# A change to a kernel

A Trainium2 kernel in Tile for eight cores. Each change is traced through the code before it is run; then its result is given, and at the end why.

## The inputs

From the reference program:

~~~python
D_MODEL = 2048
BATCH = 1
SEQ = 256
DEPTH = 2
HEAD_DIM = 64
SGU_WIDTH = D_MODEL // 2
N_SGU_HEADS = SGU_WIDTH // HEAD_DIM
SGU_HEAD_DIM = SGU_WIDTH // N_SGU_HEADS
CHUNK = 128
ATTN_WIDTH = D_MODEL - SGU_WIDTH
N_Q_HEADS = ATTN_WIDTH // HEAD_DIM
N_KV_HEADS = 4
GROUP = N_Q_HEADS // N_KV_HEADS
WINDOW = 128
BLOCK = 128
NUM_BUCKETS = 32
MAX_DISTANCE = 128
IN_WIDTH = 2 * SGU_WIDTH + N_Q_HEADS * HEAD_DIM + 2 * N_KV_HEADS * HEAD_DIM
D_FF = -(-8 * D_MODEL // (3 * 256)) * 256
EPS = 1e-6
NEG_INF = -1e30
kernel_name = "hybrid_sgu_swa_sink_trunk"
_drawn_inputs = setup_float32
def setup_float32(seed: int = 0) -> dict:
    key = jax.random.key(0)
    ks = jax.random.split(key, 20)
    f32 = jnp.float32
    nrm = lambda k, shape, sc: jax.random.normal(k, shape, f32) * sc
    gain = lambda k, shape: 1.0 + 0.02 * jax.random.normal(k, shape, f32)
    return {
        "x": jax.random.normal(ks[0], (BATCH, SEQ, D_MODEL), f32),
        "rel_bias": nrm(ks[1], (NUM_BUCKETS, N_Q_HEADS), 0.1),
        "norm1_g": gain(ks[2], (DEPTH, D_MODEL)),
        "w_in": nrm(ks[3], (DEPTH, D_MODEL, IN_WIDTH), D_MODEL ** -0.5),
        "sgu_norm_g": gain(ks[4], (DEPTH, N_SGU_HEADS, SGU_HEAD_DIM)),
        "sgu_w": nrm(ks[5], (DEPTH, N_SGU_HEADS, CHUNK, CHUNK), CHUNK ** -0.5),
        "sgu_b": gain(ks[6], (DEPTH, N_SGU_HEADS, CHUNK)),
        "q_norm_g": gain(ks[7], (DEPTH, HEAD_DIM)),
        "k_norm_g": gain(ks[8], (DEPTH, HEAD_DIM)),
        "sinks": nrm(ks[9], (DEPTH, N_Q_HEADS), 0.5),
        "out_norm_a": gain(ks[10], (DEPTH, SGU_WIDTH)),
        "out_norm_b": gain(ks[11], (DEPTH, ATTN_WIDTH)),
        "w_out": nrm(ks[12], (DEPTH, D_MODEL, D_MODEL), D_MODEL ** -0.5),
        "norm2_g": gain(ks[13], (DEPTH, D_MODEL)),
        "w_gate": nrm(ks[14], (DEPTH, D_MODEL, D_FF), D_MODEL ** -0.5),
        "w_up": nrm(ks[15], (DEPTH, D_MODEL, D_FF), D_MODEL ** -0.5),
        "w_down": nrm(ks[16], (DEPTH, D_FF, D_MODEL), D_FF ** -0.5),
    }
def setup_float32(seed=0):
    import zlib
    import numpy as np
    out = dict(_drawn_inputs(seed))
    spreads = {}
    factors = {'sgu_norm_g': 7.437,
     'sgu_b': 4.959,
     'q_norm_g': 4.72,
     'k_norm_g': 4.646,
     'out_norm_a': 3.962,
     'out_norm_b': 3.755,
     'norm2_g': 3.852,
     'sinks': 5.55}
    for name, (base, spread) in spreads.items():
        noise = np.random.default_rng([zlib.crc32(name.encode()), seed]).standard_normal(out[name].shape)
        drawn = base * np.exp(spread * noise) if base else spread * noise
        out[name] = __import__('jax').numpy.asarray(drawn.astype(out[name].dtype))
    for name, factor in factors.items():
        out[name] = (out[name] * factor).astype(out[name].dtype)
    return out
def setup_inputs():
    return {k: jnp.asarray(v).astype(jnp.bfloat16) for k, v in setup_float32(0).items()}
~~~

## The kernel

This version passes the check below.

~~~python
import math
import ml_dtypes
import numpy as np
import concourse.bass as bass
from concourse import mybir
BF = mybir.dt.bfloat16
F32 = mybir.dt.float32
F16 = mybir.dt.float16
I32 = mybir.dt.int32
ACT = mybir.ActivationFunctionType
ALU = mybir.AluOpType
AX = mybir.AxisListType
NCORE = 8
D = 2048
KC = 16
DEPTH = 2
FF = 704
FG = ((0, 384), (384, 320))
EPS = 1e-6
NEG = -1e30
GRP = [list(range(8))]
RS_K, RS_M, RS_A, RS_B = 0.5904024839401245, 1594403072.0, -2.0283148808302176, 1.8489747711995892
def input_shard_spec():
    ax = ("core_a", "core_b", "hbm")
    return {
        "rel_bias": (None, ax),
        "sgu_norm_g": (None, ax, None),
        "sgu_w": (None, ax, None, None),
        "sgu_b": (None, ax, None),
        "sinks": (None, ax),
        "out_norm_a": (None, ax),
        "out_norm_b": (None, ax),
        "w_out": (None, None, ax),
        "norm2_g": (None, ax),
        "w_gate": (None, None, ax),
        "w_up": (None, None, ax),
        "w_down": (None, ax, None),
    }
def _bucket(n):
    n = np.maximum(n, 0)
    nf = np.maximum(n, 1).astype(np.float32)
    large = 16 + (np.log(nf / np.float32(16)) / np.float32(math.log(8.0)) * np.float32(16)).astype(np.int32)
    return np.where(n < 16, n, np.minimum(large, 31))
def _onehot():
    oh = np.zeros((33, 384), np.float32)
    oh[32, :] = NEG
    for i in range(128, 256):
        oh[32, i] = 0.0
        oh[int(_bucket(np.array([255 - i]))[0]), i] = 1.0
    return oh.astype(ml_dtypes.bfloat16)
def kernel(tc, ins, outs):
    nc = tc.nc
    x_in, out = ins["x"], outs[0]
    bf = ml_dtypes.bfloat16
    c_ident = nc.inline_tensor(np.eye(128, dtype=np.float32).astype(bf), name="c_ident")
    c_anti = nc.inline_tensor(np.eye(128, dtype=np.float32)[::-1].copy().astype(bf), name="c_anti")
    c_mask = nc.inline_tensor(np.triu(np.ones((128, 128), np.float32)).astype(bf), name="c_mask")
    c_oh = nc.inline_tensor(_onehot(), name="c_oh")
    scr = nc.dram_tensor("rb_scr", [2, 384], BF)
    pid = nc.sync.partition_id()
    gpid = nc.gpsimd.partition_id()
    import contextlib
    with contextlib.ExitStack() as st:
        const = st.enter_context(tc.sbuf_pool(name="const", bufs=1))
        wp = st.enter_context(tc.sbuf_pool(name="wp", bufs=1))
        sb = st.enter_context(tc.sbuf_pool(name="sb", bufs=1))
        pz = st.enter_context(tc.psum_pool(name="pz", bufs=1))
        ptp = st.enter_context(tc.psum_pool(name="ptp", bufs=2))
        pde = st.enter_context(tc.psum_pool(name="pde", bufs=4))
        xin = []
        for b in range(2):
            xt = const.tile([128, D], BF, name=f"xin{b}")
            xin.append(xt)
        xres = [const.tile([128, 256], F32, name=f"xres{b}") for b in range(2)]
        xown = [const.tile([128, 256], BF, name=f"xown{b}") for b in range(2)]
        win = [wp.tile([128, KC, 512], BF, name=f"win{l}") for l in range(1)] * 2
        wo = [wp.tile([128, KC, 256], BF, name=f"wo{l}") for l in range(1)] * 2
        wg1 = wp.tile([128, KC, 320], BF, name="wg_1")
        wu1 = wp.tile([128, KC, 320], BF, name="wu_1")
        wg = [[wp.tile([128, KC, 384], BF, name=f"wg{l}_0"), wg1] for l in range(2)]
        wu = [[wp.tile([128, KC, 384], BF, name=f"wu{l}_0"), wu1] for l in range(2)]
        wd = [wp.tile([128, 6, D], BF, name="wd")] * 2
        kvo = (pid // 2) * 64
        loads = []
        def wdma(out, in_, depth=4):
            d = nc.sync.dma_start(out=out, in_=in_)
            if depth and len(loads) >= depth:
                tc.add_manual_dep(
                    d.ins, loads[-depth].ins.name,
                    mybir.DependencyInfo(mybir.DependencyClass.Sync, mybir.DependencyReason.DATA),
                    reason="bounded prefetch",
                )
            loads.append(d)
        def load_win(l, part, depth=5):
            w = ins["w_in"][l]
            for q in range(4):
                cs = slice(4 * q, 4 * q + 4)
                rows_ = w[512 * q : 512 * q + 512, :]
                rows_ = rows_.rearrange("(c p) n -> p c n", p=128)
                pieces = (
                    ((0, pid * 128 + 2048, 128), (128, kvo + 3072, 64), (192, kvo + 3328, 64)),
                    ((256, pid * 128, 128), (384, pid * 128 + 1024, 128)),
                )[part]
                for dst, off, n in pieces:
                    wdma(win[l][:, cs, dst : dst + n], rows_[:, :, bass.ds(off, n)], depth)
        def load_wo(l, depth=5):
            w = ins["w_out"][l].rearrange("(c p) n -> p c n", p=128)
            for q in range(4):
                cs = slice(4 * q, 4 * q + 4)
                wdma(wo[l][:, cs, :], w[:, cs, :], depth)
        def load_gu(l, groups=(0, 1)):
            for g in groups:
                o, n = FG[g]
                for w, t in (("w_gate", wg), ("w_up", wu)):
                    src = ins[w][l].rearrange("(c p) n -> p c n", p=128)
                    for q in range(8):
                        cs = slice(2 * q, 2 * q + 2)
                        wdma(t[l][g][:, cs, :], src[:, cs, o : o + n])
        def load_wd(l):
            if l == 0:
                nc.gpsimd.memset(wd[l][64:128, 5, :], 0.0)
            for k in range(6):
                n = 128 if k < 5 else 64
                for hf in range(2):
                    wdma(
                        wd[l][0:n, k, 1024 * hf : 1024 * hf + 1024],
                        ins["w_down"][l][128 * k : 128 * k + n, 1024 * hf : 1024 * hf + 1024],
                    )
        nc.scalar.preload_act_table(ACT.Gelu)
        def load_x(b):
            for hf in range(2):
                nc.sync.dma_start(
                    out=xin[b][:, 1024 * hf : 1024 * hf + 1024],
                    in_=x_in[0, 128 * b : 128 * b + 128, 1024 * hf : 1024 * hf + 1024],
                )
        load_x(0)
        load_win(0, 0, 0)
        load_x(1)
        load_win(0, 1, 0)
        sw = const.tile([128, 4, 128], BF, name="sw")
        mask = const.tile([128, 128], BF, name="mask")
        gs = const.tile([128, 4, 64], BF, name="gs")
        nc.sync.dma_start(out=sw[:], in_=ins["sgu_w"][:, :, :, :].rearrange("l h t s -> t (l h) s"))
        nc.sync.dma_start(out=mask[:], in_=c_mask[:, :])
        nc.sync.dma_start(
            out=gs[:].rearrange("p a d -> p (a d)"),
            in_=ins["sgu_norm_g"][:, :, :].rearrange("l h d -> (l h d)").unsqueeze(0).to_broadcast([128, 256]),
        )
        for b in range(2):
            nc.sync.dma_start(out=xown[b][:], in_=x_in[0, 128 * b : 128 * b + 128, bass.ds(pid * 256, 256)])
        load_wo(0, 0)
        load_gu(0)
        ident = const.tile([128, 128], BF, name="ident")
        nc.scalar.dma_start(out=ident[:], in_=c_ident[:, :])
        identh = const.tile([128, 128], F16, name="identh")
        nc.vector.tensor_copy(identh[:], ident[:])
        rows0 = const.tile([16, 128], BF, name="rows0")
        nc.scalar.dma_start(out=rows0[:], in_=ins["norm1_g"][0].rearrange("(c p) -> c p", p=128))
        oh = const.tile([33, 384], BF, name="oh")
        nc.gpsimd.dma_start(out=oh[:], in_=c_oh[:, :])
        relb = const.tile([33, 2], BF, name="relb")
        nc.vector.memset(relb[:], 1.0)
        nc.gpsimd.dma_start(out=relb[0:32, :], in_=ins["rel_bias"][:, :])
        rows = const.tile([18, 128], BF, name="rows")
        for h in range(2):
            nc.gpsimd.dma_start(out=rows[10:12, 64 * h : 64 * h + 64], in_=ins["q_norm_g"][:, :])
            nc.gpsimd.dma_start(out=rows[12:14, 64 * h : 64 * h + 64], in_=ins["k_norm_g"][:, :])
        nc.gpsimd.dma_start(
            out=rows[0:2, :], in_=ins["norm1_g"][1, bass.ds(gpid * 256, 256)].rearrange("(c p) -> c p", p=128)
        )
        nc.gpsimd.dma_start(out=rows[2:6, :], in_=ins["norm2_g"][:, :].rearrange("l (c p) -> (l c) p", p=128))
        nc.gpsimd.dma_start(out=rows[6:8, :], in_=ins["out_norm_a"][:, :])
        nc.gpsimd.dma_start(out=rows[8:10, :], in_=ins["out_norm_b"][:, :])
        nc.gpsimd.dma_start(out=rows[14:18, :], in_=ins["sgu_b"][:, :, :].rearrange("l h t -> (l h) t"))
        anti = const.tile([128, 128], BF, name="anti")
        nc.gpsimd.dma_start(out=anti[:], in_=c_anti[:, :])
        snk = const.tile([128, 4], BF, name="snk")
        nc.gpsimd.dma_start(
            out=snk[:], in_=ins["sinks"][:, :].rearrange("l h -> (l h)").unsqueeze(0).to_broadcast([128, 4])
        )
        G = const.tile([128, 34], F32, name="G")
        Gq = const.tile([128, 2, 3], F32, name="Gq")
        gs8 = const.tile([128, 4, 64], F32, name="gs8")
        nsnk = const.tile([128, 4], F32, name="nsnk")
        rbs = const.tile([2, 384], BF, name="rbs")
        T = const.tile([128, 2, 256], BF, name="T")
        wT = const.tile([128, 4, 128], BF, name="wT")
        SQD = math.sqrt(float(D))
        def constants():
            yield "at", 3500
            yield "pe", 16
            pg0 = ptp.tile([128, 16], BF, name="pg0", tag="tp")
            nc.tensor.transpose(pg0[:], rows0[:], ident[0:16, 0:16])
            yield "dve", 90
            nc.vector.tensor_scalar(out=G[:, 0:16], in0=pg0[:], scalar1=SQD, scalar2=None, op0=ALU.mult)
            yield "at", 5600
            yield "pe", 384
            prb = ptp.tile([2, 384], F32, name="prb", tag="tp")
            nc.tensor.matmul(prb[:], lhsT=relb[:], rhs=oh[:], start=True, stop=True)
            yield "act", 1000
            nc.scalar.copy(rbs[:], prb[:])
            nc.scalar.dma_start(out=scr[:, :], in_=rbs[:])
            yield "at", 9300
            yield "act", 400
            nc.scalar.dma_start(out=T[:], in_=bass.AP(scr, 0, [[1, 128], [384, 2], [1, 256]]))
            yield "at", 11000
            yield "pe", 18
            pg = ptp.tile([128, 18], BF, name="pg", tag="tp")
            nc.tensor.transpose(pg[:], rows[:], ident[0:18, 0:18])
            yield "dve", 450
            nc.vector.tensor_copy(G[:, 16:34], pg[:])
            nc.vector.tensor_scalar(out=G[:, 16:22], in0=G[:, 16:22], scalar1=SQD, scalar2=None, op0=ALU.mult)
            nc.vector.tensor_scalar(out=G[:, 22:26], in0=G[:, 22:26], scalar1=32.0, scalar2=None, op0=ALU.mult)
            nc.vector.tensor_scalar(out=G[:, 28:30], in0=G[:, 28:30], scalar1=8.0, scalar2=None, op0=ALU.mult)
            for l in range(2):
                nc.vector.tensor_copy(Gq[:, l, 0:2], G[:, 26 + l : 27 + l].to_broadcast([128, 2]))
                nc.vector.tensor_copy(Gq[:, l, 2:3], G[:, 28 + l : 29 + l])
            nc.vector.tensor_scalar(out=nsnk[:], in0=snk[:], scalar1=-1.0, scalar2=None, op0=ALU.mult)
            yield "set", "G"
            yield "at", 19200
            yield "pe", 512
            pw = ptp.tile([128, 4, 128], BF, name="pw", tag="tp")
            for i in range(4):
                nc.tensor.transpose(pw[:, i, :], sw[:, i, :], ident[:])
            yield "dve", 620
            nc.vector.tensor_tensor(out=wT[:], in0=pw[:], in1=mask[:].unsqueeze(1).to_broadcast([128, 4, 128]), op=ALU.mult)
            nc.gpsimd.tensor_scalar(out=gs8[:], in0=gs[:], scalar1=8.0, scalar2=None, op0=ALU.mult)
            yield "set", "W"
            yield "at", 21500
            for b in range(2):
                nc.gpsimd.tensor_scalar(out=xres[b][:], in0=xown[b][:], scalar1=scl[b][:], scalar2=None, op0=ALU.mult)
            yield "set", "xres"
        qnz = [const.tile([128, 384], F16, name=f"qnz{b}") for b in range(2)]
        hbuf = [const.tile([128, 768], BF, name=f"h{b}") for b in range(2)]
        for b in range(2):
            nc.gpsimd.memset(qnz[b][:], 0.0)
            nc.gpsimd.memset(hbuf[b][:, 704:768], 0.0)
        mixs = [const.tile([128, 260], BF, name=f"mixs{b}") for b in range(2)]
        xs = [const.tile([128, 258], F16, name=f"xs{b}") for b in range(2)]
        part = xin
        rA = [const.tile([128, NCORE, 260], BF, name=f"rA{b}") for b in range(2)]
        rD = [const.tile([128, NCORE, 256], BF, name=f"rD{b}") for b in range(2)]
        rX = [const.tile([128, NCORE, 258], F16, name=f"rX{b}") for b in range(2)]
        fin = [const.tile([128, 256], BF, name=f"fin{b}") for b in range(2)]
        xT0 = [const.tile([128, KC, 128], F16, name=f"xT0_{b}") for b in range(2)]
        rF = [t[:].bitcast(BF).rearrange("p c t -> p (c t)").rearrange("p (r f) -> p r f", r=NCORE) for t in xT0]
        qk = [[const.tile([128, 3, 128], F16, name=f"qk{l}{b}") for b in range(2)] for l in range(2)]
        vb = [[const.tile([128, 64], BF, name=f"vb{l}{b}") for b in range(2)] for l in range(2)]
        def rstd(dst, src, n, eps=None):
            w = src.shape[1]
            xh = sb.tile([128, w], F32, name="nxh", bufs=6)
            y = sb.tile([128, w], F32, name="ny", bufs=4)
            t = sb.tile([128, w], F32, name="nt", bufs=4)
            yield "dve", 80
            nc.vector.tensor_scalar(
                out=xh[:], in0=src, scalar1=float(n * EPS) if eps is None else eps, scalar2=RS_K, op0=ALU.add, op1=ALU.mult
            )
            yield "dve", 70
            nc.vector.tensor_scalar(
                out=y[:].bitcast(I32), in0=xh[:].bitcast(I32), scalar1=-0.5, scalar2=RS_M, op0=ALU.mult, op1=ALU.add
            )
            if w == 1:
                yield "dve", 130
                nc.vector.scalar_tensor_tensor(out=t[:], in0=y[:], scalar=y[:], in1=xh[:], op0=ALU.mult, op1=ALU.mult)
            else:
                yield "dve", 70
                nc.vector.tensor_tensor(out=t[:], in0=y[:], in1=y[:], op=ALU.mult)
                yield "dve", 70
                nc.vector.tensor_tensor(out=t[:], in0=t[:], in1=xh[:], op=ALU.mult)
            yield "dve", 70
            nc.vector.scalar_tensor_tensor(out=xh[:], in0=t[:], scalar=RS_A, in1=t[:], op0=ALU.add, op1=ALU.mult)
            yield "dve", 70
            nc.vector.scalar_tensor_tensor(out=dst, in0=xh[:], scalar=RS_B, in1=y[:], op0=ALU.add, op1=ALU.mult)
        scl = [const.tile([128, 1], F32, name=f"scl{b}") for b in range(2)]
        eps = [const.tile([128, 1], F32, name=f"eps{b}") for b in range(2)]
        def set_eps(b):
            nc.vector.tensor_scalar(
                out=eps[b][:], in0=scl[b][:], scalar1=scl[b][:], scalar2=float(D * EPS), op0=ALU.mult, op1=ALU.mult
            )
        def xstat(b):
            ss = sb.tile([128, 1], F32, name=f"ss{b}", bufs=2)
            v = rX[b][:, :, 256:258].bitcast(F32).rearrange("p r o -> p o r")
            yield "dve", 85
            nc.vector.tensor_reduce(out=ss[:], in_=v, axis=AX.X, op=ALU.add)
            r = sb.tile([128, 1], F32, name=f"r{b}", bufs=2)
            yield from rstd(r[:], ss[:], D, eps=eps[b][:])
            e64 = sb.tile([128, 1], F32, name=f"e64{b}", bufs=2)
            yield "dve", 70
            nc.vector.tensor_scalar(
                out=e64[:], in0=ss[:], scalar1=eps[b][:], scalar2=64 * EPS, op0=ALU.add, op1=ALU.mult
            )
            yield "dve", 70
            nc.vector.tensor_tensor(out=scl[b][:], in0=scl[b][:], in1=r[:], op=ALU.mult)
            nc.gpsimd.tensor_scalar(out=xres[b][:], in0=xres[b][:], scalar1=r[:], scalar2=None, op0=ALU.mult)
            yield "dve", 130
            set_eps(b)
            return r, e64
        st0 = [const.tile([128, 1], F32, name=f"st0_{b}") for b in range(2)]
        hT = [const.tile([128, 6, 128], BF, name=f"hT{b}") for b in range(2)]
        XT_AT = (2800, 11000)
        QKV_AT = [5700, 7400, 8900, 10100]
        UV_AT = [13500, 15300, 16800, 18200]
        EXCH = 3700
        def start(b):
            yield "at", XT_AT[b]
            sh = sb.tile([128, 4], F32, name="sh", bufs=2)
            jk = rD[b][:].rearrange("p r f -> p (r f)")
            def sq_act(i):
                cs = slice(512 * i, 512 * i + 512)
                yield "act", 520
                nc.scalar.activation(jk[:, cs], xin[b][:, cs], ACT.Square, accum_out=sh[:, i : i + 1])
            def sq_dve(i):
                cs = slice(512 * i, 512 * i + 512)
                yield "dve", 600
                nc.vector.scalar_tensor_tensor(
                    out=jk[:, cs], in0=xin[b][:, cs], scalar=1.0, in1=xin[b][:, cs],
                    op0=ALU.mult, op1=ALU.mult, accum_out=sh[:, i : i + 1],
                )
            def second():
                yield "at", XT_AT[b] + 950
                yield from sq_dve(3)
                yield "set", ("sq", b)
            yield "spawn", second()
            yield from sq_act(0)
            yield from sq_act(1)
            yield "at", XT_AT[b] + 950
            yield from sq_act(2)
            yield "wait", ("sq", b)
            yield "dve", 70
            nc.vector.tensor_reduce(out=st0[b][:], in_=sh[:], axis=AX.X, op=ALU.add)
            yield from rstd(scl[b][:], st0[b][:], D)
            dg = [sb.tile([128, 128], BF, name=f"dg{i}", bufs=2) for i in range(2)]
            yield "dve", 100
            nc.vector.tensor_scalar(out=dg[0][:], in0=ident[:], scalar1=scl[b][:], scalar2=None, op0=ALU.mult)
            yield "dve", 130
            nc.vector.scalar_tensor_tensor(
                out=dg[1][:], in0=ident[:], scalar=scl[b][:], in1=dg[0][:], op0=ALU.mult, op1=ALU.subtract
            )
            for q in range(4):
                if b == 1 and q == 2:
                    yield "wait", ("sc", 0, 0)
                yield "pe", 1024
                if b == 0 and q == 2:
                    px = pz.tile([128, 4, 128], F32, name="px", tag="z1")
                elif b == 0 and q == 3:
                    px = pde.tile([128, 4, 128], F32, name="px", tag="de")
                else:
                    px = ptp.tile([128, 4, 128], F32, name="px", tag="tp")
                for i in range(4):
                    c = 4 * q + i
                    for h in range(2):
                        nc.tensor.matmul(
                            px[:, i, :], lhsT=xin[b][:, 128 * c : 128 * c + 128], rhs=dg[h][:], start=(h == 0), stop=(h == 1)
                        )
                yield "spawn", xt_part(b, q, px)
        def xt_part(b, q, px):
            def on_act(i0):
                yield "act", 251 * (4 - i0)
                for i in range(i0, 4):
                    c = 4 * q + i
                    nc.scalar.activation(xT0[b][:, c, :], px[:, i, :], ACT.Copy, scale=G[:, c : c + 1])
            def on_dve(n):
                yield "dve", 150 * n
                nc.vector.tensor_tensor(
                    out=xT0[b][:, 4 * q : 4 * q + n, :],
                    in0=px[:, 0:n, :],
                    in1=G[:, 4 * q : 4 * q + n].unsqueeze(2).to_broadcast([128, n, 128]),
                    op=ALU.mult,
                )
            if q != 1 and (b == 0 or q != 3):
                yield from on_dve(4)
            else:
                yield from on_act(0)
            yield "set", ("xt", b, q)
            if q == 3:
                yield "dve", 130
                set_eps(b)
        def lhs_x(b, l, c):
            if l == 0:
                return xT0[b][:, c, :]
            return rX[b][:, c // 2, (c % 2) * 128 : (c % 2) * 128 + 128]
        def stage_ab(cc, sem, l, b):
            r, e64 = 1.0, None
            rr = {}
            if l:
                def stats():
                    rr["r"], rr["e"] = yield from xstat(b)
                    yield "set", ("r", l, b)
                yield "spawn", stats()
            early = l == 0 and b == 1
            if not early:
                yield "acq", "z"
            zs = [None, None]
            def mm(i, q):
                if zs[i] is None:
                    pool, tag = (pde, "de") if early else (pz, f"z{i}")
                    zs[i] = pool.tile([128, 512], F32, name=f"z{i}", tag=tag)
                for c in range(4 * q, 4 * q + 4):
                    nc.tensor.matmul(
                        zs[i][:, 0:256], lhsT=lhs_x(b, l, c), rhs=win[l][:, c, 256 * i : 256 * i + 256],
                        start=(c == 0), stop=(c == KC - 1),
                    )
            for q in range(4):
                if l == 0:
                    yield "wait", ("xt", b, q)
                    yield "at", QKV_AT[q]
                yield "pe", 4 * 256
                mm(0, q)
            if l:
                yield "wait", ("r", l, b)
                r, e64 = rr["r"][:], rr["e"][:]
            if not early:
                yield "spawn", attention(l, b, zs[0], r, e64)
            for q in range(4):
                if l == 0:
                    yield "at", UV_AT[q]
                yield "pe", 4 * 256
                mm(1, q)
            if b == 1 and l + 1 < DEPTH:
                load_win(l + 1, 0)
                load_win(l + 1, 1)
            if not early:
                yield "rel", "z"
            else:
                yield "spawn", attention(l, b, zs[0], r, e64)
            yield from sgu(l, b, zs[1], r)
            yield "wait", ("attn", l, b)
            mx = mixs[b]
            cc.remote_dma_broadcast_einops(
                rA[b][:].bitcast(F32), mx[:].bitcast(F32), remote_sem=sem, repeat="R p f -> S p R f"
            )
            cc.wait_inc(sem, 16, acquire=[rA[b][:]])
            yield "set", ("mix", l, b)
            yield "d", EXCH
        def attention(l, b, z, r, e64):
            mx = mixs[b]
            stats = mx[:, 256:260].bitcast(F32)
            s3 = sb.tile([128, 3], F32, name="s3", bufs=2)
            j3 = sb.tile([128, 192], BF, name="j3q", bufs=2)
            yield "act", 700
            for h in (2, 0, 1):
                nc.scalar.activation(
                    j3[:, 64 * h : 64 * h + 64], z[:, 64 * h : 64 * h + 64], ACT.Square, accum_out=s3[:, h : h + 1]
                )
            nc.scalar.activation(vb[l][b][:], z[:, 192:256], ACT.Copy, scale=r)
            if l == 0 and b == 0:
                yield "act", 0, "exp"
                nc.scalar.preload_act_table(ACT.Exp)
            r3 = sb.tile([128, 3], F32, name="r3", bufs=2)
            yield from rstd(r3[:], s3[:], 64, eps=e64)
            qn = qnz[b]
            yield "dve", 460
            nc.vector.tensor_tensor(
                out=qn[:, 0:384].rearrange("p (h d) -> p h d", d=192)[:, :, 0:64],
                in0=z[:, 0:128].rearrange("p (h d) -> p h d", d=64),
                in1=r3[:, 0:2].unsqueeze(2).to_broadcast([128, 2, 64]),
                op=ALU.mult,
            )
            nc.vector.tensor_scalar(
                out=qn[:, 256:384].rearrange("p (h d) -> p h d", d=64),
                in0=z[:, 128:192].unsqueeze(1).to_broadcast([128, 2, 64]),
                scalar1=r3[:, 2:3],
                scalar2=None,
                op0=ALU.mult,
            )
            if l == 0:
                yield "wait", "G"
            yield "pe", 384
            tq = ptp.tile([128, 3, 128], F16, name="tq", tag="tp")
            for i in range(3):
                nc.tensor.transpose(tq[:, i, :], qn[:, 128 * i : 128 * i + 128], identh[:])
            yield "dve", 470
            nc.vector.tensor_tensor(
                out=qk[l][b][:], in0=tq[:], in1=Gq[:, l, :].unsqueeze(2).to_broadcast([128, 3, 128]), op=ALU.mult
            )
            yield "set", ("kv", l, b)
            if l == 0 and b == 1:
                yield "wait", ("gelu", 0, 1)
            for j in range(b + 1):
                yield "wait", ("kv", l, j)
            nk = 128 * (b + 1)
            yield "pe", 4 * nk
            sc = ptp.tile([128, 2, 256], F32, name="sc", tag="tp")
            scv = sc[:, :, 0:nk]
            nc.tensor.matmul(scv, lhsT=anti[:], rhs=T[:, :, 256 - nk : 256], start=True, stop=False, skip_group_check=True)
            for h in range(2):
                for j in range(b + 1):
                    nc.tensor.matmul(
                        sc[:, h, 128 * j : 128 * j + 128], lhsT=qk[l][b][:, h, :], rhs=qk[l][j][:, 2, :],
                        start=False, stop=(h == 1 and j == b), skip_group_check=True,
                    )
            yield "set", ("sc", l, b)
            nm = sb.tile([128, 2], F32, name="nm", bufs=2)
            yield "dve", 331 + 267 * b
            nc.vector.tensor_reduce(out=nm[:], in_=scv, axis=AX.X, op=ALU.max, negate=True)
            nm2 = sb.tile([128, 2], F32, name="nm2", bufs=2)
            yield "dve", 71
            nc.vector.tensor_tensor(out=nm2[:], in0=nm[:], in1=nsnk[:, 2 * l : 2 * l + 2], op=ALU.min)
            es = sb.tile([128, 2], F32, name="es", bufs=2)
            den = sb.tile([128, 2], F32, name="den", bufs=2)
            P = sb.tile([128, 2, 256], BF, name="P", bufs=2)
            def sink_part():
                yield "dve", 71
                nc.vector.tensor_tensor(out=es[:], in0=nm2[:], in1=nsnk[:, 2 * l : 2 * l + 2], op=ALU.subtract)
                yield "act", 95, "exp"
                nc.scalar.activation(es[:], es[:], ACT.Exp)
                yield "set", ("exp", l, b)
                yield "wait", ("P", l, b)
                yield "dve", 71
                nc.vector.tensor_tensor(out=rd[:], in0=den[:], in1=es[:], op=ALU.add)
                yield "dve", 81
                nc.vector.reciprocal(rd[:], rd[:])
                yield "set", ("rd", l, b)
            rd = sb.tile([128, 2], F32, name="rd", bufs=2)
            yield "act", 690 + 210 * b, "exp"
            for h in range(2):
                nc.scalar.activation(
                    P[:, h, 0:nk], sc[:, h, 0:nk], ACT.Exp, bias=nm2[:, h : h + 1], accum_out=den[:, h : h + 1]
                )
            yield "set", ("P", l, b)
            yield "spawn", sink_part()
            yield "pe", 256 * (b + 1)
            tp = ptp.tile([128, 2, 2, 128], BF, name="tpP", tag="tp")
            PT = sb.tile([128, 2, 2, 128], BF, name="PT", bufs=2)
            for h in range(2):
                for j in range(b + 1):
                    nc.tensor.transpose(tp[:, h, j, :], P[:, h, 128 * j : 128 * j + 128], ident[:])
            yield "dve", 198 + 133 * b
            nc.vector.tensor_copy(PT[:, :, 0 : b + 1, :], tp[:, :, 0 : b + 1, :])
            yield "pe", 128 * (b + 1)
            pv = ptp.tile([128, 2, 64], F32, name="pv", tag="tp")
            for h in range(2):
                for j in range(b + 1):
                    nc.tensor.matmul(
                        pv[:, h, :], lhsT=PT[:, h, j, :], rhs=vb[l][j][:], start=(j == 0), stop=(j == b)
                    )
            yield "wait", ("rd", l, b)
            ob = sb.tile([128, 2, 64], BF, name="ob", bufs=2)
            yield "dve", 202
            nc.vector.tensor_tensor(out=ob[:], in0=pv[:], in1=rd[:].unsqueeze(2).to_broadcast([128, 2, 64]), op=ALU.mult)
            yield "spawn", norm_part(("sb", l, b), ob, stats[:, 1:2])
            yield "pe", 128
            tb = ptp.tile([128, 128], BF, name="tb", tag="tp")
            nc.tensor.transpose(tb[:], ob[:].rearrange("p h d -> p (h d)"), ident[:])
            yield "dve", 192
            nc.vector.tensor_scalar(
                out=mx[:, 128:256], in0=tb[:], scalar1=G[:, 24 + l : 25 + l], scalar2=None, op0=ALU.mult
            )
            yield "wait", ("sb", l, b)
            yield "set", ("attn", l, b)
        def norm_part(tok, o, dst):
            j1 = sb.tile([128, 128], BF, name="j1", bufs=2)
            yield "act", 300
            nc.scalar.activation(j1[:], o[:].rearrange("p h d -> p (h d)"), ACT.Square, accum_out=dst)
            yield "set", tok
        def sgu(l, b, z, r):
            mx = mixs[b]
            stats = mx[:, 256:260].bitcast(F32)
            if l == 0:
                yield "wait", ("exp", 0, 0)
            uv = sb.tile([128, 256], BF, name=f"uv{b}")
            s2 = sb.tile([128, 2], F32, name="s2", bufs=2)
            j0 = sb.tile([128, 128], BF, name="j0", bufs=2)
            yield "act", 700, "gelu"
            nc.scalar.activation(uv[:, 128:256], z[:, 128:256], ACT.Gelu, scale=r)
            for h in range(2):
                nc.scalar.activation(
                    j0[:, 64 * h : 64 * h + 64], uv[:, 128 + 64 * h : 192 + 64 * h], ACT.Square, accum_out=s2[:, h : h + 1]
                )
            def u_part():
                yield "act", 158, "gelu"
                nc.scalar.activation(uv[:, 0:128], z[:, 0:128], ACT.Gelu, scale=r)
                yield "set", ("gelu", l, b)
            yield "spawn", u_part()
            rv = sb.tile([128, 2], F32, name="rv", bufs=2)
            yield from rstd(rv[:], s2[:], 64)
            if l == 0:
                yield "wait", "W"
            vn = sb.tile([128, 2, 64], BF, name="vn", bufs=2)
            yield "dve", 390
            for h in range(2):
                nc.vector.scalar_tensor_tensor(
                    out=vn[:, h, :], in0=uv[:, 128 + 64 * h : 192 + 64 * h], scalar=rv[:, h : h + 1],
                    in1=gs8[:, 2 * l + h, :], op0=ALU.mult, op1=ALU.mult,
                )
            yield "pe", 128
            pg2 = ptp.tile([128, 128], F32, name="pgate", tag="tp")
            for h in range(2):
                nc.tensor.matmul(pg2[:, 64 * h : 64 * h + 64], lhsT=wT[:, 2 * l + h, :], rhs=vn[:, h, :], start=True, stop=True)
            yield "wait", ("gelu", l, b)
            oa = sb.tile([128, 2, 64], BF, name="oa", bufs=2)
            yield "dve", 390
            for h in range(2):
                nc.vector.scalar_tensor_tensor(
                    out=oa[:, h, :], in0=pg2[:, 64 * h : 64 * h + 64], scalar=G[:, 30 + 2 * l + h : 31 + 2 * l + h],
                    in1=uv[:, 64 * h : 64 * h + 64], op0=ALU.add, op1=ALU.mult,
                )
            yield "spawn", norm_part(("sa", l, b), oa, stats[:, 0:1])
            yield "pe", 128
            ta = ptp.tile([128, 128], BF, name="ta", tag="tp")
            nc.tensor.transpose(ta[:], oa[:].rearrange("p h d -> p (h d)"), ident[:])
            yield "dve", 192
            nc.vector.tensor_scalar(
                out=mx[:, 0:128], in0=ta[:], scalar1=G[:, 22 + l : 23 + l], scalar2=None, op0=ALU.mult
            )
            yield "wait", ("sa", l, b)
        def send_x(cc, sem, b, xb, gcol, then=None):
            def sq_part():
                j3 = sb.tile([128, 256], BF, name="j3", bufs=2)
                yield "act", 400
                nc.scalar.activation(j3[:], xb[:], ACT.Square, accum_out=xs[b][:, 256:258].bitcast(F32))
                yield "set", ("sx", b, gcol)
            yield "spawn", sq_part()
            yield "pe", 256
            tx = ptp.tile([128, 2, 128], F16, name="tx", tag="tp")
            for j in range(2):
                nc.tensor.transpose(tx[:, j, :], xb[:, 128 * j : 128 * j + 128], identh[:])
            yield "dve", 335
            nc.vector.tensor_tensor(
                out=xs[b][:, 0:256].rearrange("p (j t) -> p j t", j=2),
                in0=tx[:],
                in1=G[:, gcol : gcol + 2].unsqueeze(2).to_broadcast([128, 2, 128]),
                op=ALU.mult,
            )
            yield "wait", ("sx", b, gcol)
            cc.remote_dma_broadcast_einops(
                rX[b][:].bitcast(F32), xs[b][:].bitcast(F32), remote_sem=sem, repeat="R p f -> S p R f"
            )
            cc.wait_inc(sem, 16, acquire=[rX[b][:]])
            yield "set", ("x", b, gcol - 18)
            done["x"] = True
            if then:
                yield "dve", 396
                then()
            yield "d", EXCH
        def stage_c(cc, sem, l, b):
            ss = sb.tile([128, 2], F32, name="ssab", bufs=2)
            rab = sb.tile([128, 2], F32, name="rab", bufs=2)
            ras = sb.tile([128, 2], F32, name="ras", bufs=2)
            def stats():
                yield "dve", 85
                nc.vector.tensor_reduce(
                    out=ss[:], in_=rA[b][:, :, 256:260].bitcast(F32).rearrange("p r s -> p s r"), axis=AX.X, op=ALU.add
                )
                yield from rstd(rab[:], ss[:], 1024)
                yield "dve", 70
                nc.vector.tensor_scalar(out=ras[:], in0=rab[:], scalar1=scl[b][:], scalar2=None, op0=ALU.mult)
                yield "set", ("rab", l, b)
            yield "spawn", stats()
            yield "acq", "z"
            ys = [pz.tile([128, 512], F32, name=f"y{i}", tag=f"z{i}") for i in range(2)]
            t2 = sb.tile([128, 256], F32, name="t2", bufs=2)
            def half0():
                yield "wait", ("rab", l, b)
                if l == 0:
                    yield "wait", "xres"
                yield "dve", 396
                nc.vector.scalar_tensor_tensor(
                    out=t2[:], in0=ys[0][:, 0:256], scalar=ras[:, 0:1], in1=xres[b][:], op0=ALU.mult, op1=ALU.add
                )
                yield "set", ("t2", l, b)
            for half in range(2):
                for q in range(2):
                    yield "pe", 4 * 256
                    for c in range(4 * q, 4 * q + 4):
                        nc.tensor.matmul(
                            ys[half][:, 0:256],
                            lhsT=rA[b][:, c, 128 * half : 128 * half + 128],
                            rhs=wo[l][:, 8 * half + c, :],
                            start=(c == 0),
                            stop=(c == 7),
                        )
                if half == 0:
                    yield "spawn", half0()
            if b == 1 and l + 1 < DEPTH:
                load_wo(l + 1)
                load_gu(l + 1, (0,))
            yield "rel", "z"
            yield "wait", ("t2", l, b)
            xb = sb.tile([128, 256], F16, name="xb", bufs=2)
            yield "dve", 396
            nc.vector.scalar_tensor_tensor(
                out=xb[:], in0=ys[1][:, 0:256], scalar=ras[:, 1:2], in1=t2[:], op0=ALU.mult, op1=ALU.add
            )
            yield from send_x(
                cc, sem, b, xb, 18 + 2 * l,
                lambda: nc.vector.scalar_tensor_tensor(
                    out=xres[b][:], in0=ys[1][:, 0:256], scalar=ras[:, 1:2], in1=t2[:], op0=ALU.mult, op1=ALU.add
                ),
            )
        def stage_d(l, b):
            rr = {}
            def stats():
                r, _ = yield from xstat(b)
                rh = sb.tile([128, 1], F32, name="rh", bufs=4)
                yield "dve", 70
                nc.vector.tensor_scalar(out=rh[:], in0=r[:], scalar1=0.5, scalar2=None, op0=ALU.mult)
                r2 = sb.tile([128, 1], F32, name="r2", bufs=4)
                yield "dve", 70
                nc.vector.tensor_tensor(out=r2[:], in0=r[:], in1=rh[:], op=ALU.mult)
                rr["r"], rr["rh"] = r, rh
                sgs[l, b, "rr"] = r2
                yield "set", ("rd", l, b, "d")
            yield "spawn", stats()
            for g, (o, n) in enumerate(FG):
                pgt = pde.tile([128, 512], F32, name="pgt", tag="de")
                put = pde.tile([128, 512], F32, name="put", tag="de")
                for w, pt in ((wg, pgt), (wu, put)):
                    for c in range(KC):
                        if c % 2 == 0:
                            yield "pe", 2 * n
                        lt = rX[b][:, c // 2, (c % 2) * 128 : (c % 2) * 128 + 128]
                        nc.tensor.matmul(pt[:, 0:n], lhsT=lt, rhs=w[l][g][:, c, :], start=(c == 0), stop=(c == KC - 1))
                    if w is wg:
                        yield "spawn", silu_part(l, b, g, pt, rr, n)
                if b == 1 and g == 1 and l + 1 < DEPTH:
                    load_gu(l + 1, (1,))
                yield "spawn", h_part(l, b, g, put, o, n)
        sgs = {}
        done = {}
        warmt = const.tile([128, 512], BF, name="warmt")
        nc.vector.memset(warmt[:], 0.0)
        def silu_part(l, b, g, pt, rr, n):
            yield "wait", ("rd", l, b, "d")
            r, rh = rr["r"], rr["rh"]
            sg = sb.tile([128, 384], F32, name="sg", bufs=2)
            yield "act", 480
            nc.scalar.activation(sg[:, 0:n], pt[:, 0:n], ACT.Tanh, scale=rh[:])
            yield "dve", 469
            nc.vector.scalar_tensor_tensor(
                out=sg[:, 0:n], in0=sg[:, 0:n], scalar=1.0, in1=pt[:, 0:n], op0=ALU.add, op1=ALU.mult
            )
            sgs[l, b, g] = sg
            yield "set", ("sg", l, b, g)
        def h_part(l, b, g, put, o, n):
            yield "wait", ("sg", l, b, g)
            yield "dve", 469
            nc.vector.scalar_tensor_tensor(
                out=hbuf[b][:, o : o + n], in0=sgs[l, b, g][:, 0:n], scalar=sgs[l, b, "rr"][:], in1=put[:, 0:n],
                op0=ALU.mult, op1=ALU.mult,
            )
            yield "set", ("h", l, b, g)
        def stage_e(cc, sem, l, b):
            pd = [None] * 4
            def mm(n, ks):
                if pd[n] is None:
                    pd[n] = pde.tile([128, 512], F32, name="pd", tag="de")
                for kk in ks:
                    nc.tensor.matmul(
                        pd[n][:], lhsT=hT[b][:, kk, :], rhs=wd[l][:, kk, 512 * n : 512 * n + 512],
                        start=(kk == 0), stop=(kk == 5),
                    )
            def th_group(g):
                yield "wait", ("h", l, b, g)
                yield "pe", 384
                th = ptp.tile([128, 3, 128], BF, name="th", tag="tp")
                for j in range(3):
                    nc.tensor.transpose(th[:, j, :], hbuf[b][:, 384 * g + 128 * j : 384 * g + 128 * j + 128], ident[:])
                yield "act", 480
                nc.scalar.copy(hT[b][:, 3 * g : 3 * g + 3, :], th[:])
                yield "set", ("hT", l, b, g)
            yield "spawn", th_group(0)
            yield "spawn", th_group(1)
            yield "wait", ("hT", l, b, 0)
            for n in range(4):
                yield "pe", 1536
                mm(n, (0, 1, 2))
            yield "wait", ("hT", l, b, 1)
            def evac(n):
                dst = part[b][:, 512 * n : 512 * n + 512]
                if n % 2 == 0:
                    yield "act", 620
                    nc.scalar.copy(dst, pd[n][:])
                else:
                    yield "dve", 598
                    nc.vector.tensor_copy(dst, pd[n][:])
                yield "set", ("part", l, b, n)
            for n in range(4):
                yield "pe", 1536
                mm(n, (3, 4, 5))
                yield "spawn", evac(n)
            if b == 1 and l + 1 < DEPTH:
                load_wd(l + 1)
            yield "rel", "de"
            yield "bulk", 0
            for n in range(4):
                yield "wait", ("part", l, b, n)
            cc.remote_dma_broadcast_einops(
                rD[b][:], part[b][:].rearrange("p (s f) -> p s f", s=8), remote_sem=sem, rearrange="R p S f -> S p R f"
            )
            cc.wait_inc(sem, 16, acquire=[rD[b][:]])
            yield "d", EXCH
        def stage_f(cc, sem, l, b):
            last = l + 1 == DEPTH
            if last:
                iscl = sb.tile([128, 1], F32, name="iscl", bufs=2)
                yield "dve", 70
                nc.vector.reciprocal(iscl[:], scl[b][:])
                nc.gpsimd.tensor_scalar(out=xres[b][:], in0=xres[b][:], scalar1=iscl[:], scalar2=None, op0=ALU.mult)
            yield "pe", 2048
            pf = ptp.tile([128, 256], F32, name="pf", tag="tp")
            for q in range(NCORE):
                nc.tensor.matmul(pf[:], lhsT=ident[:], rhs=rD[b][:, q, :], start=(q == 0), stop=(q == NCORE - 1))
            if not last:
                xb = sb.tile([128, 256], F16, name="xb", bufs=2)
                yield "dve", 396
                nc.vector.scalar_tensor_tensor(
                    out=xb[:], in0=pf[:], scalar=scl[b][:], in1=xres[b][:], op0=ALU.mult, op1=ALU.add
                )
                yield from send_x(
                    cc, sem, b, xb, 16,
                    lambda: nc.vector.scalar_tensor_tensor(
                        out=xres[b][:], in0=pf[:], scalar=scl[b][:], in1=xres[b][:], op0=ALU.mult, op1=ALU.add
                    ),
                )
            else:
                yield "dve", 396
                nc.vector.tensor_tensor(out=fin[b][:], in0=pf[:], in1=xres[b][:], op=ALU.add)
                yield "d", 0
                cc.remote_dma_broadcast_einops(rF[b], fin[b][:], remote_sem=sem, repeat="R p f -> S p R f")
                cc.wait_inc(sem, 16, acquire=[rF[b]])
        def chain(cc, sems, b):
            yield from start(b)
            if b == 0:
                yield "wait", ("xt", 0, 2)
            if b == 1:
                load_wd(0)
            for l in range(DEPTH):
                yield from stage_ab(cc, next(sems), l, b)
                yield from stage_c(cc, next(sems), l, b)
                yield "bulk", 1
                yield "acq", "de"
                yield from stage_d(l, b)
                yield from stage_e(cc, next(sems), l, b)
                yield from stage_f(cc, next(sems), l, b)
        def warm():
            scratch = pde.tile([128, 512], F32, name="scratch", tag="de")
            yield "at", 300
            while not done.get("x"):
                yield "pe", 256
                nc.tensor.matmul(scratch[:, 0:256], lhsT=warmt[:, 0:128], rhs=warmt[:, 0:256], start=True, stop=True)
        def drive(chains):
            th = [dict(g=c, c=(0, 1, -1, 2)[i], ready=0.0, bulk=2 * (i == 3), want=None, tok=None, step=None) for i, c in enumerate(chains)]
            free = {"pe": 0.0, "act": 0.0, "dve": 0.0}
            held, toks, table = {}, {}, "gelu"
            while th:
                best = None
                for n, x in enumerate(th):
                    if held.get(x["want"], x["c"]) != x["c"] or (x["tok"] is not None and x["tok"] not in toks):
                        continue
                    at = x["ready"] if x["tok"] is None else max(x["ready"], toks[x["tok"]])
                    if x["want"]:
                        at = max(at, toks.get(("free", x["want"]), 0.0))
                    if x["step"] is None:
                        key = (at, 0, 0, 0, n)
                    else:
                        key = (max(at, free[x["step"][0]]), 1, x["bulk"], x["c"], n)
                    if best is None or key < best[0]:
                        best = (key, x, at)
                assert best is not None, [(x["c"], x["want"], x["tok"]) for x in th]
                _, x, at = best
                x["ready"] = at
                x["tok"] = None
                if x["want"]:
                    held[x["want"]] = x["c"]
                    x["want"] = None
                if x["step"] is not None:
                    eng, cost, *tab = x["step"]
                    t0 = max(at, free[eng])
                    if eng == "pe":
                        free[eng] = t0 + cost / (1.2 if t0 < 8500 else 1.95)
                        x["ready"], x["lag"] = free[eng], 80
                    else:
                        if tab and tab[0] != table:
                            t0 = max(t0, free[eng] + 1283)
                            table = tab[0]
                        free[eng] = t0 + cost
                        x["ready"] = free[eng] + 130
                    x["step"] = None
                try:
                    a, *d = next(x["g"])
                except StopIteration:
                    th.remove(x)
                    continue
                if a != "pe":
                    x["ready"] += x.pop("lag", 0)
                x.pop("lag", None)
                if a in free:
                    x["step"] = (a, *d)
                    continue
                (d,) = d
                if a == "at":
                    x["ready"] = max(x["ready"], d)
                elif a == "d":
                    x["ready"] += d
                elif a == "acq":
                    x["want"] = d
                elif a == "rel":
                    held.pop(d, None)
                    toks["free", d] = x["ready"]
                elif a == "bulk":
                    x["bulk"] = d
                elif a == "spawn":
                    th.append(dict(g=d, c=x["c"], ready=x["ready"], bulk=x["bulk"] and 0, want=None, tok=None, step=None))
                elif a == "set":
                    toks[d] = x["ready"]
                elif a == "wait":
                    x["tok"] = d
        shared = [t[:] for g in (rA, rD, rX, xT0) for t in g]
        with tc.collective(replica_groups=GRP, shared_outs=shared, sems=16) as cc:
            it = iter(cc.sems)
            sems = [[next(it) for _ in range(8)] for _ in range(2)]
            E = mybir.EngineType
            with tc.manual_schedule(engines={E.PE, E.Pool, E.Activation, E.DVE}):
                drive([chain(cc, iter(sems[0]), 0), chain(cc, iter(sems[1]), 1), constants(), warm()])
        for b in range(2):
            nc.sync.dma_start(out=out[0, 128 * b : 128 * b + 128, :], in_=rF[b].rearrange("p r f -> p (r f)"))
~~~

## The check

Each version is built for the chip and then run in the instruction-level simulator with its race detector on. The run must end, and the outputs must be finite and agree with the reference within bounds. A version can fail by a data race, a semaphore race, a deadlock, NaN or inf, wrong values, a read of memory that it has not written, or a refusal by the build. The simulator fills memory that was never written with NaN and refuses most reads of bytes that still belong to an earlier tile. Tile gives a tile its slot at its first write; tiles of one tag take their slots in the order in which the code first writes them, while other ready work may be reordered; a deadlock over slots is found when the kernel is built.

## Change 1, to the kernel above

~~~diff
--- before.py
+++ after.py
@@ -300,7 +300,7 @@
         XT_AT = (2800, 11000)
         QKV_AT = [5700, 7400, 8900, 10100]
         UV_AT = [13500, 15300, 16800, 18200]
-        EXCH = 3700
+        EXCH = 3500
         def start(b):
             yield "at", XT_AT[b]
             sh = sb.tile([128, 4], F32, name="sh", bufs=2)
@@ -337,8 +337,6 @@
                 out=dg[1][:], in0=ident[:], scalar=scl[b][:], in1=dg[0][:], op0=ALU.mult, op1=ALU.subtract
             )
             for q in range(4):
-                if b == 1 and q == 2:
-                    yield "wait", ("sc", 0, 0)
                 yield "pe", 1024
                 if b == 0 and q == 2:
                     px = pz.tile([128, 4, 128], F32, name="px", tag="z1")
@@ -431,6 +429,7 @@
             )
             cc.wait_inc(sem, 16, acquire=[rA[b][:]])
             yield "set", ("mix", l, b)
+            yield "pen", 0
             yield "d", EXCH
         def attention(l, b, z, r, e64):
             mx = mixs[b]
@@ -820,6 +819,7 @@
                 cc.remote_dma_broadcast_einops(rF[b], fin[b][:], remote_sem=sem, repeat="R p f -> S p R f")
                 cc.wait_inc(sem, 16, acquire=[rF[b]])
         def chain(cc, sems, b):
+            yield "pen", 600 * b
             yield from start(b)
             if b == 0:
                 yield "wait", ("xt", 0, 2)
@@ -840,7 +840,7 @@
                 yield "pe", 256
                 nc.tensor.matmul(scratch[:, 0:256], lhsT=warmt[:, 0:128], rhs=warmt[:, 0:256], start=True, stop=True)
         def drive(chains):
-            th = [dict(g=c, c=(0, 1, -1, 2)[i], ready=0.0, bulk=2 * (i == 3), want=None, tok=None, step=None) for i, c in enumerate(chains)]
+            th = [dict(g=c, c=(0, 1, -1, 2)[i], ready=0.0, bulk=2 * (i == 3), pen=0, want=None, tok=None, step=None) for i, c in enumerate(chains)]
             free = {"pe": 0.0, "act": 0.0, "dve": 0.0}
             held, toks, table = {}, {}, "gelu"
             while th:
@@ -854,7 +854,7 @@
                     if x["step"] is None:
                         key = (at, 0, 0, 0, n)
                     else:
-                        key = (max(at, free[x["step"][0]]), 1, x["bulk"], x["c"], n)
+                        key = (max(at, free[x["step"][0]]) + x["pen"], 1, x["bulk"], x["c"], n)
                     if best is None or key < best[0]:
                         best = (key, x, at)
                 assert best is not None, [(x["c"], x["want"], x["tok"]) for x in th]
@@ -900,8 +900,11 @@
                     toks["free", d] = x["ready"]
                 elif a == "bulk":
                     x["bulk"] = d
+                    x["pen"] = 200 * d
+                elif a == "pen":
+                    x["pen"] = d
                 elif a == "spawn":
-                    th.append(dict(g=d, c=x["c"], ready=x["ready"], bulk=x["bulk"] and 0, want=None, tok=None, step=None))
+                    th.append(dict(g=d, c=x["c"], ready=x["ready"], bulk=0, pen=x["pen"], want=None, tok=None, step=None))
                 elif a == "set":
                     toks[d] = x["ready"]
                 elif a == "wait":
~~~

### Trace

1. The diff in order.
 - `EXCH = 3700` becomes `3500`. It is a planning number yielded as `"d"`, and touches no memory.
 - `start(1)` loses `yield "wait", ("sc", 0, 0)` before its third `px`, a `ptp` tile with tag "tp" and 2 slots.
 - `stage_ab` gains `yield "pen", 0` after `("mix", l, b)`.
 - `chain` gains `yield "pen", 600 * b`, so 0 for chain 0 and 600 for chain 1.
 - `drive`'s records gain `pen=0`. This covers all four starting generators, `constants()` and `warm()` among them.
 - The key of a pending step becomes `max(at, free[...]) + x["pen"]`.
 - `"bulk"` sets `pen = 200 * d`, `"pen"` sets it directly, and spawned threads inherit it.
 - No semaphore, shape, operand or pool size changes. Only the emission order on PE, Activation, DVE and Pool changes, and `manual_schedule` fixes that order.

2. Handling of the new token: `(d,) = d` unpacks one value, and `elif a == "pen": x["pen"] = d` takes it. `"pen"` is not in `free`, so it cannot be mistaken for an engine step. This closes.

3. Does the lost `"sc"` wait break the "tp" slots? A cycle can come from a tile's reader queued on its engine behind a reader of the tile two later. The answer depends on when chain 1's `px` steps are emitted, so the order comes first.

4. PE order with penalties. `warm()` loops `while not done.get("x")` with `yield "pe", 256`. After each step its `ready` equals `free["pe"]`, because the 80 of lag is added only when the next token is not "pe". Its key is therefore `free["pe"] + 0`. A chain 1 PE step that is ready has key `free["pe"] + 600`. The key's first field decides, so `bulk` 2 no longer puts warm last. Warm wins every time, and chain 1 issues no PE step until `done["x"]` is set.

5. Does chain 0 reach `done["x"] = True` without chain 1's PE work? `attention(0,0)` waits for "G" and its own tokens. `sgu(0,0)` waits for `("exp",0,0)` and "W". `stage_c` waits for "xres" from `constants()`, whose Pool lines read `scl[1]`. That is written by DVE steps of `start(1)`, which need no PE and only have keys 600 higher. So chain 0 arrives. Call the moment X, when `send_x` of layer 0 sets `done["x"]`. The pending warm step still runs, so PE becomes free at F, between about X+131 and X+262.

6. Chain 1 from F. Each `px` step costs 1024/1.95 = 525, and the following spawn adds 80, so steps start 605 apart: px0 at F, px1 at F+605, px2 at F+1210, px3 at F+1815. Readers for q = 0 and 2 are on DVE, for q = 1 and 3 on Activation. R0 has key F+1205, equal to px1's, and comes just after it by index. px2 has key F+1810, so R0 is emitted before px2 takes its slot. R1 likewise precedes px3. The suspicion of step 3 closes for these tiles.

7. `load_wd(0)` is emitted as `start(1)` ends, about F+2420, before chain 0's `stage_e(0)` reads `wd`. That closes.

8. Next comes chain 1's `stage_ab(0,1)`. There `early` is true, so `zs` comes from `pde`, tag "de", with no `acq`. Its first QKV step, `mm(0,0)`, runs at F+2420 and takes a "de" slot for z0. Each later one follows a `"wait", ("xt", 1, q)`, so lag applies: `mm(0,1)` at F+3025, `mm(0,2)` ready at F+3630 and `mm(0,3)` ready at F+4235. The keys are 600 higher: F+3625, F+4230, F+4835.

9. Chain 0 from X. The `then()` step costs 396 plus 130, and `"d", EXCH` adds 3500, so it is ready at X+4026. `"bulk", 1` sets its penalty to 200. `"acq", "de"` succeeds because early chain 1 never holds that lock. The first `stage_d` PE step has key X+4226. `mm(0,1)` has key at most X+3887 and goes first. `mm(0,2)` has key at least X+4361 and goes after. z0 is left half accumulated with chunks 8 to 15 unissued.

10. Can chain 1 slip its remaining steps into `stage_d`? Chain 0's successive PE steps have key `free["pe"] + 200`, or +280 after a spawn, against `free["pe"] + 600`. None gets in through both groups of `FG`. Tiles there: z0, `pgt`, `put` and the second `pgt` fill the four slots. The second `put` needs one back, and the first `pgt` is freed by Tanh and a DVE step that need no later PE work. So `stage_d` itself can run.

11. The gap at the start of `stage_e`, counting from the end of `stage_d`'s last PE step: `th_group(0)` runs at 80 to 277, and its Activation copy makes `("hT",0,0,0)` at 277+80+480+130 = 967. The first `pd` step therefore has key 1167. `mm(0,2)` has key 277+600 = 877, and `th_group(1)` has about 679+200 = 879, a near tie.
 - If `mm(0,2)` wins, it ends at 802. `mm(0,3)` is ready at 882 with key 1482 at least, above 1167.
 - If `th_group(1)` wins, PE is free at 876 and `mm(0,2)` has key 1476, also above 1167.
 Either way `mm(0,3)` is emitted after the first `pd` step. Steps n = 0 to 3 then run with key `free["pe"] + 200`, so all four `pd` first writes precede `mm(0,3)`.

12. Slots at that point. `pde` has `bufs=4`. z0 is live, since its `stop=(c == KC - 1)` matmul and attention's reads are still to come. pd0, pd1 and pd2 take the other three. pd3's first matmul needs a slot. pd0 to pd2 are released only by `evac(n)`, after `mm(n, (3, 4, 5))`, which sits later on PE. z0 needs `mm(0,3)`, also later on PE. `manual_schedule` fixes PE's order, so none can pass the blocked pd3 matmul. The wait closes on itself.

13. Sensitivity: could `mm(0,3)` come before `stage_d`? Its key is at least X+4966, so chain 0 would have to be ready some 740 later than X+4026. Its only intermediate step is `then()` on DVE. R0 of chain 1 has key at least F+1205, so it cannot delay that. The margin holds.

14. Other places: `load_win(1)` is emitted after chain 1's UV steps, later than in the earlier plan. If the run got that far, its order against chain 0's layer 1 reads of the shared `win` would matter. The slot cycle is met first, at build.

15. Weighing: the token handling and the "tp" readers close. The certain fault is five live "de" tiles in four slots, because the unpenalised `warm()` starves chain 1 and the unlocked early z0 straddles chain 0's `stage_e`. The forecast is a deadlock over slots found when the kernel is built.

Verdict before the run: it deadlocks (chance of passing: 7 in 100).

### Result

The version deadlocked.

~~~text
concourse.bass_interp.DeadlockException: Deadlock detected!
Tile pd_890 (needed by I-891, InstMatmult from kernel.py::748) is waiting for a slot of tag 'de' of pool 'pde' (bufs=4); all of that tag's slots are held by pd_877, pd_882, pd_886, z0_754.
If the tiles on a line above must be live at the same time, raise bufs= for their tag or give some of them another tag.
Core 0, ins I-892, InstMatmult from kernel.py::748 deadlocked waiting for instruction I-891, InstMatmult from kernel.py::748 to start in instruction I-892
Core 0, ins I-893, InstMatmult from kernel.py::748 deadlocked waiting for instruction I-892, InstMatmult from kernel.py::748 to start in instruction I-893
Core 0, ins I-897, InstTensorCopy from kernel.py::772 deadlocked waiting for instruction I-896, InstMatmult from kernel.py::748 to complete in instruction I-897
Core 0, ins I-901, InstTensorCopy from kernel.py::775 deadlocked waiting for instruction I-900, InstMatmult from kernels/t
~~~

## Trying a fix

Steps 4, 11 and 12 found it: pd_890, for I-891, lacks a slot because z0_754, pd_877, pd_882 and pd_886 hold all four. Unpenalised `warm()` starves chain 1. Warm must rank behind penalised PE work, while penalties must not delay the DVE and Activation readers that free slots.

~~~diff
--- before.py
+++ after.py
@@ -841,5 +841,5 @@
                 nc.tensor.matmul(scratch[:, 0:256], lhsT=warmt[:, 0:128], rhs=warmt[:, 0:256], start=True, stop=True)
         def drive(chains):
-            th = [dict(g=c, c=(0, 1, -1, 2)[i], ready=0.0, bulk=2 * (i == 3), pen=0, want=None, tok=None, step=None) for i, c in enumerate(chains)]
+            th = [dict(g=c, c=(0, 1, -1, 2)[i], ready=0.0, bulk=2 * (i == 3), pen=600 * (i == 3), want=None, tok=None, step=None) for i, c in enumerate(chains)]
             free = {"pe": 0.0, "act": 0.0, "dve": 0.0}
             held, toks, table = {}, {}, "gelu"
@@ -855,5 +855,5 @@
                         key = (at, 0, 0, 0, n)
                     else:
-                        key = (max(at, free[x["step"][0]]) + x["pen"], 1, x["bulk"], x["c"], n)
+                        key = (max(at, free[x["step"][0]]) + x["pen"] * (x["step"][0] == "pe"), 1, x["bulk"], x["c"], n)
                     if best is None or key < best[0]:
                         best = (key, x, at)
~~~

With both penalties at 600, a ready chain 1 PE step ties with warm and wins on `bulk`, so early z0 and z1 finish before chain 0's `stage_d`. Readers keep their unpenalised place. Memory totals stay the same. The remaining risk is the two "tp" slots: without the `"sc"` wait, the `px` tiles interleave differently with chain 0's attention tiles, and a reader queued late could close another cycle. A pass is more likely than not. Chance of passing: 70 in 100.

The patched version passed the check.

The run confirms the version as patched in the simulator; it was not run on a chip. The patch cures the fault for the check. It gives up the penalty on DVE and Activation steps, and warm no longer outranks an unpenalised PE step that is due within 600 of PE being free. "penalties must not delay" the readers is a precaution: step 6 clears penalised readers, and neither hunk was run alone, so the second is not proven necessary.

## Why change 1 failed

The rule comes from the code: `pde` has `bufs=4` under tag "de", `manual_schedule` keeps PE in the order that `drive` emits, and a slot returns only after its tile's last access. The surcharge stood on top of engine-free time, so waiting never used it up. Before the change there was no penalty: a ready chain 1 step tied with warm, and warm lost the tie by `bulk` 2.

On a chip. The build stops while the instructions are being ordered, so no program exists and nothing reaches a chip.

The trace in hindsight. The forecast of a slot deadlock was right. Steps 4, 8 and 12 decide it and hold. In step 11, if `mm(0,2)` wins the near tie, `th_group(1)` runs next and PE is free only at 999, so 1167 becomes 1199 and `mm(0,3)` has 1599, which leaves the order as it was. The planner's own numbers settle the near tie: 876.9 lies below 879, so `mm(0,2)` goes first. Either way the outcome is the same. Step 14's doubt about `load_win(1)` was not run in the failing order. The patched version keeps the `("sc", 0, 0)` wait out and passed, so the simulator found no fault from that removal in its order.

To carry over. When a planner's priority key that fixes engine order is changed, check whether the penalty expires with waiting, and whether an always-ready filler thread can starve a chain. Then count the live tiles of each tag where the delayed chain's half-finished accumulation meets another chain's tiles.
